# A change to a kernel

A Trainium2 kernel in Tile. Each change is traced through the code before it is run; then its result is given, and at the end why.

## The inputs

From the reference program:

~~~python
D_MODEL = 1024
BATCH = 1
SEQ = 512
DEPTH = 1
SSD_EXPAND = 2
SSD_D_INNER = SSD_EXPAND * D_MODEL
SSD_HEAD_DIM = 64
SSD_N_HEADS = SSD_D_INNER // SSD_HEAD_DIM
SSD_N_GROUPS = 4
SSD_D_STATE = 128
SSD_CONV = 4
SSD_CHUNK = 128
SSD_CONV_DIM = SSD_D_INNER + 2 * SSD_N_GROUPS * SSD_D_STATE
ATT_HEAD_DIM = 64
ATT_N_HEADS = D_MODEL // ATT_HEAD_DIM
ATT_N_KV = 4
ATT_WINDOW = 128
ATT_BLOCK = 128
ATT_SCALE = ATT_HEAD_DIM ** -0.5
ROPE_THETA = 500000.0
ROPE_DIM = ATT_HEAD_DIM // 4
MOE_N_GROUPS = 8
MOE_EXPERTS_PER_GROUP = 8
MOE_N_EXPERTS = MOE_N_GROUPS * MOE_EXPERTS_PER_GROUP
MOE_TOP_K = 2
MOE_D_FF = 256
MOE_BLOCK = 128
RMS_EPS = 1e-6
COL_Z = SSD_D_INNER
COL_XBC = SSD_CONV_DIM
COL_DT = SSD_N_HEADS
COL_Q = ATT_N_HEADS * ATT_HEAD_DIM
COL_K = ATT_N_KV * ATT_HEAD_DIM
COL_V = ATT_N_KV * ATT_HEAD_DIM
COL_GATE = D_MODEL
IN_COLS = COL_Z + COL_XBC + COL_DT + COL_Q + COL_K + COL_V + 2 * COL_GATE
DEPTH_2 = 2
N_META = 16
BLOCK_Q = 128
SB_HEADS = 16
EPS = 1e-6
def setup_inputs(seed=0):
    out = dict(first_inputs(seed))
    for name, value in second_inputs(seed + 1).items():
        if name != "x":
            out[name + "_2"] = value
    return out
def setup_inputs(seed=0):
    import zlib
    import numpy as np
    out = dict(_drawn_inputs(seed))
    spreads = {}
    factors = {'ssd_norm_g': 2.845,
     'q_norm_g': 8.0,
     'k_norm_g': 7.701,
     'sinks': 64.0,
     'b_router_group': 4.063,
     'b_router_expert': 4.328,
     'kv_norm_g_2': 2.823,
     'kv_k_norm_g_2': 6.59,
     'b_norm_g_2': 5.737,
     'b_q_norm_g_2': 5.703,
     'b_subln_g_2': 3.027}
    for name, (base, spread) in spreads.items():
        noise = np.random.default_rng([zlib.crc32(name.encode()), seed]).standard_normal(out[name].shape)
        drawn = base * np.exp(spread * noise) if base else spread * noise
        out[name] = __import__('jax').numpy.asarray(drawn.astype(out[name].dtype))
    for name, factor in factors.items():
        out[name] = (out[name] * factor).astype(out[name].dtype)
    return out
~~~

## The kernel

This version passes the check below. Parts that the changes do not touch are left out, as marked.

~~~python
import math
from contextlib import ExitStack
import numpy as np
import concourse.bass as bass
import concourse.tile as tile
from concourse import mybir
F32 = mybir.dt.float32
F32R = mybir.dt.float32r
BF16 = mybir.dt.bfloat16
I32 = mybir.dt.int32
AF = mybir.ActivationFunctionType
ALU = mybir.AluOpType
# ... lines 13 to 49 left out
class K:
# ... lines 51 to 56 left out
    def setup(self):
        tc, ctx, nc = self.tc, self.ctx, self.nc
        self.cp = ctx.enter_context(tc.tile_pool(name="cst", bufs=1))
        self.st = ctx.enter_context(tc.tile_pool(name="st", bufs=1))
        self.gp = ctx.enter_context(tc.tile_pool(name="gp", bufs=1))
        self.ps = ctx.enter_context(tc.tile_pool(name="ps", bufs=1, space=PSUM))
        self.dr = ctx.enter_context(tc.tile_pool(name="dr", bufs=1, space=DRAM))
# ... lines 64 to 71 left out
        self.xs = ExitStack()
        self.xp = self.xs.enter_context(tc.tile_pool(name="xp", bufs=1, side="right"))
# ... lines 74 to 79 left out
    def S(self, dt=F32, name="s"):
        return self.act.tile([128, self.slot], dt, tag="s", bufs=self.NS, name=name)
    def P(self, tag="m", bufs=6, name="pm"):
        return self.ps.tile([128, 512], F32, tag=tag, bufs=bufs, name=name)
    def pin(self, ins):
        return self.tc.keep_in_program_order(ins)
    @property
    def PV(self):
        k = self
        class Pinned:
            def __getattr__(self, name):
                f = getattr(k.nc.vector, name)
                return lambda *a, **kw: k.pin(f(*a, **kw))
# ... lines 93 to 98 left out
        return self.P(tag="d", bufs=2, name="pd")
    def load(self, src, w):
        nc = self.nc
        raw = self.st.tile([128, 2112], F32, tag="raw", bufs=self.NRAW, name="raw")
        nc.sync.dma_start(raw[:, :w], src)
        return raw
    def load_split(self, src, w, K=8, raw=None, g=None):
        nc = self.nc
        raw = self.load(src, w) if raw is None else raw
        if g is not None:
            for x in (slice(0, K // 2), slice(K // 2, K)):
                r3 = raw[:, :w].rearrange("p (k c) -> p k c", k=K)[:, x]
                nc.gpsimd.tensor_tensor(r3, r3, g[:, x].unsqueeze(2).to_broadcast([128, K // 2, w // K]), op=ALU.mult)
        h = self.st.tile([128, 2112], F32R, tag="wh", bufs=self.NSPL, name="wh")
        l = self.st.tile([128, 2112], F32R, tag="wl", bufs=self.NSPL, name="wl")
        for x in (slice(0, w // 2), slice(w // 2, w)):
            nc.scalar.activation(h[:, x], raw[:, x], AF.Copy)
            nc.vector.tensor_tensor(l[:, x], raw[:, x], h[:, x].bitcast(F32), op=ALU.subtract)
        return h[:, :w].rearrange("p (k c) -> p k c", k=K), l[:, :w].rearrange("p (k c) -> p k c", k=K)
    def split(self, src, w=T1, scale=None, eng="v"):
        nc = self.nc
        h, l = self.S(F32R, name="xh"), self.S(F32R, name="xl")
        self.split_to(h[:, :w], l[:, :w], src, scale)
        return h, l
    def split_to(self, h, l, src, scale=None):
        nc = self.nc
        if scale is None:
            nc.scalar.activation(h, src, AF.Copy)
            nc.vector.tensor_tensor(l, src, h.bitcast(F32), op=ALU.subtract)
        else:
# ... lines 129 to 141 stand in the diff
            self.nc.vector.tensor_copy(out, in_)
        else:
            self.nc.scalar.activation(out, in_, AF.Copy)
    def rsqrt(self, out, ss, scale, n, name="rs", rows=128):
        nc = self.nc
        v = self.sm.tile([128, 80], F32, tag="rsv", bufs=2, name=name + "v")[0:rows, :n]
        y = self.sm.tile([128, 80], F32, tag="rsy", bufs=2, name=name + "y")[0:rows, :n]
        t = self.sm.tile([128, 80], F32, tag="rst", bufs=2, name=name + "t")[0:rows, :n]
# ... lines 150 to 163 left out
    def weave(self, main, fills, per_step):
        due = 0.0
        for w in main:
            due = min(due, 4.0) + (per_step if per_step is not None else w)
            while due > 0 and fills:
                c = next(fills[0], None)
                if c is None:
                    fills.pop(0)
                else:
                    due -= c
    def rest(self, fills):
        for f in fills:
            for _ in f:
                pass
# ... lines 178 to 181 left out
    def block1_body(self):
# ... lines 183 to 186 left out
        for t in range(4):
            xt.append([self.S(name="xa")[:, :512] for _ in range(2)])
# ... lines 189 to 228 left out
        self.rest([self.dense_x(conv, 0, 4, raw0)])
        cs = self.sincos(posi)
        dq = [[self.S(name="dq") for _ in range(3)] for _ in range(4)]
        dtr = sm.tile([128, 4, 32], F32, name="dtr")
        for u in range(6):
            w = 264 if u < 4 else 256
            src = I["w_dq264"][u] if u < 4 else I["w_dq256"][u - 4]
            wh, wl = self.load_split(src, 8 * w)
            for t in range(4):
                p = self.PD()
                ts = slice(t * 128, (t + 1) * 128)
                self.mm3(p[:, :w], lambda k: hh[k][:, ts], lambda k: hl[k][:, ts], lambda k: wh[:, k], lambda k: wl[:, k])
# ... lines 241 to 246 left out
        fills = [self.dense_x(conv, 4, 12), self.dense_z(0, 4)]
        self.weave(self.swa(dq, qkg, snk, cs), fills, None)
        self.rest(fills)
        acc = [[None] * 2 for _ in range(4)]
        ya = [[None] * 2 for _ in range(4)]
        del hh, hl
        fills = [self.dense_z(4, 8), self.dense_g()]
        self.wide = 1
        self.weave(self.ssd(dskT, sgT, acc, ya, fills), fills, None)
        self.wide = 2
        self.rest(fills)
        x2 = [[self.S(name="x2") for _ in range(2)] for _ in range(4)]
        th = [[self.S(name="th")[:, :512] for _ in range(2)] for _ in range(4)]
# ... lines 260 to 276 left out
        step = 0
        for _ in self.ssd_out(3, self.last_norm, acc):
            n, t = step // 4, step % 4
# ... lines 280 to 282 left out
            step += 1
            if step == 6:
# ... lines 285 to 287 left out
        for n in range(4):
            wh, wl = self.load_split(I["w_out"][n], 2048)
# ... lines 290 to 292 left out
            for t in range(4):
                ts = slice(t * 128, (t + 1) * 128)
                p = self.PD()
                self.mm3(p[:, :256], lambda k: mh[k][:, ts], lambda k: ml[k][:, ts], lambda k: wh[:, k], lambda k: wl[:, k])
                d = x2[t][n // 2][:, (n % 2) * 256:(n % 2 + 1) * 256]
                nc.vector.tensor_tensor(d, p[:, :256], d, op=ALU.add)
                if n == 3:
                    if t == 2:
                        lg = [self.logits(q, x2[2 * q:2 * q + 2], N) for q in range(2)]
                        next(lg[0])
                    n2 = self.norm2(t, x2[t], N)
                    next(n2)
                    if t == 3:
                        next(lg[1])
                    self.rest([n2])
        self.h2_split(N, 0, 4)
        next(lg[0])
        next(lg[1])
        self.rest(lg)
        self.W0 = self.expert_w(0)
        self.wide = 0
    def norm2_prep(self):
# ... lines 315 to 317 left out
        N = dict(g2=[self.S(name="g2")[:, :512] for _ in range(2)], h2={})
# ... lines 319 to 321 left out
        wr = [self.S(name="wr")[:, :288] for _ in range(2)]
# ... lines 323 to 326 left out
        for i, w in enumerate(N["wr"]):
# ... lines 328 to 335 left out
    def norm2(self, t, x2, N):
# ... lines 337 to 346 left out
        N["h2"][t] = [self.S(name="h2")[:, :512] for _ in range(2)]
# ... lines 348 to 350 left out
    def h2_split(self, N, t0, t1):
        nc = self.nc
        for t in range(t0, t1):
            for h in N["h2"][t]:
                hi, lo = self.X("h2h"), self.X("h2l")
                self.h2[0].append(hi)
                self.h2[1].append(lo)
                x = nc.scalar.activation(hi, h, AF.Copy)
                if t == 3:
                    self.pin(x)
                (nc.vector if t == 3 else nc.gpsimd).tensor_tensor(lo, h, hi.bitcast(F32), op=ALU.subtract)
# ... lines 362 to 397 left out
    def router(self):
        nc, pool, rt, CAP = self.nc, self.mt, self.rt, self.CAP
        lg = self.lg
        V = nc.vector
        T = lambda shape, name, dt=F32: rt.tile(shape, dt, name=name)
        K = lambda shape, name, dt=F32: pool.tile(shape, dt, name=name)
# ... lines 404 to 412 left out
        V.tensor_reduce(el, el4, axis=AX.X, op=ALU.add)
        v1, oh1, f1 = self.first_max(el, 8, "a")
        el2 = T([128, 4, 8], "el2")
        V.scalar_tensor_tensor(el2, oh1, NEG, el, op0=ALU.mult, op1=ALU.add)
        v2, oh2, f2 = self.first_max(el2, 8, "b")
        oh = T([128, 4, 8], "oh12")
        V.tensor_tensor(oh, oh1, oh2, op=ALU.add)
# ... lines 420 to 440 left out
        jk = lambda: self.mp.tile([128, 512], F32, tag="lo", bufs=2, name="jk").rearrange("p (k t e) -> p k t e", k=2, t=4)
# ... lines 442 to 453 left out
        V.tensor_scalar(slot, rank, float(CAP), 8192.0, op0=ALU.is_ge, op1=ALU.mult)
        V.tensor_tensor(eid, eid, rank, op=ALU.add)
        V.tensor_tensor(slot, slot, eid, op=ALU.add)
# ... lines 457 to 460 left out
        V = self.PV
# ... lines 462 to 465 left out
        V.tensor_tensor(sta, cum, cnt, op=ALU.subtract)
# ... lines 467 to 473 left out
        V.tensor_reduce(pg, e, axis=AX.X, op=ALU.add)
        V.reciprocal(pg, pg)
        V.tensor_scalar(s, e2, 1.0, None, op0=ALU.add)
        V.reciprocal(s, s)
        gw = self.gw = [K([128, 4], "gw0"), K([128, 4], "gw1")]
        V.tensor_tensor(gw[0], s, pg, op=ALU.mult)
        V.tensor_tensor(gw[1], gw[0], e2, op=ALU.mult)
        ab = []
        for k in range(2):
            for t in range(4):
                A, B = [rt.tile([128, n], F32, tag="A" + x, bufs=8, name="A" + x) for x, n in (("a", CAP), ("b", 64))]
# ... lines 485 to 498 left out
        V.tensor_tensor(pos, pos, rank, op=ALU.add)
    def moe(self):
        nc, tc, I, CAP = self.nc, self.tc, self.I, self.CAP
        V = nc.vector
        pool = tc.tile_pool
        with pool(name="mt", bufs=1) as self.mt, pool(name="mr", bufs=1) as self.mr, pool(name="mp", bufs=1) as self.mp, ExitStack() as ys:
# ... lines 505 to 528 left out
            W = self.W0
            old = None
            xg = self.xgs[0]
            for e in range(64):
                g, i = divmod(e, GE)
                A = (xg[:, :, i], W)
# ... lines 535 to 541 left out
                if e < 63:
                    W = self.expert_w(e + 1)
# ... lines 544 to 569 left out
                old = sg
# ... lines 571 to 589 left out
        V = self.PV
# ... lines 591 to 595 left out
        V = nc.vector
# ... lines 597 to 608 left out
    def combine_begin(self, hT):
        nc, I = self.nc, self.I
        V = nc.vector
        with self.tc.tile_pool(name="x2p", bufs=1, side="right") as xp:
            prow = self.mp.tile([128, 4, 256], F32R, tag="perm", bufs=2, name="prow").rearrange("p a b -> p (a b)").bitcast(F32)
            for k in range(2):
                pr = self.P()
                for t in range(4):
                    A = xp.tile([128, 128], F32, tag="dg", bufs=2, name="dg")
# ... lines 618 to 649 left out
    def combine(self, hT, PT):
        nc = self.nc
        V = nc.vector
        with self.tc.tile_pool(name="cb", bufs=1, side="right") as cb:
# ... lines 654 to 674 left out
    def overflow(self):
        nc, tc, I, CAP = self.nc, self.tc, self.I, self.CAP
        NB, NM = 1024 // CAP + 1, 511 // CAP + 1
        V = nc.vector
        pa, tab, ph, pq, py, po = [self.P() for _ in range(6)]
# ... lines 680 to 682 left out
        xt = self.mp.tile([128, 512], F32, tag="lo", bufs=2, name="oxt")[:, :8 * CAP]
        idx = self.c[:, C_IOTA:C_IOTA + 64]
        with tc.If(self.full > CAP):
            with tc.tile_pool(name="ov", bufs=1) as ov:
# ... lines 687 to 713 left out
                for k in range(2):
# ... lines 715 to 725 left out
                    for t in range(4):
                        A = ov.tile([128, CAP], F32, tag="oA", bufs=2, name="oA")
# ... lines 728 to 736 left out
                with tc.For_i(0, n, 1) as i:
# ... lines 738 to 745 left out
                    for k, (bp, pp) in enumerate(places):
                        V.tensor_scalar(inb[k], bp, ci, None, op0=ALU.is_equal)
                        for t in range(4):
                            A = perm[t] if k == 0 else ov.tile([128, CAP], F32, tag="oA", bufs=2, name="oA")
# ... lines 750 to 780 left out
        for _ in range(n):
# ... lines 782 to 796 left out
    def expert_w(self, e):
        nc = self.nc
        first = e == 0
        W = []
# ... lines 801 to 816 left out
    def expert_l(self, e, p):
        nc, mp, CAP = self.nc, self.mp, self.CAP
        V = nc.vector
        lo = mp.tile([128, 512], F32, tag="lo", bufs=2, name="lo")[0:CAP]
# ... lines 821 to 826 left out
    def expert_t(self, sg, last=False):
# ... lines 828 to 842 left out
        py = self.P()
# ... lines 844 to 958 left out
        self.oT = {}
# ... lines 960 to 973 left out
    def swa_scores(self, dq, qT, kT, kv, n, mask, snk):
        nc, sm = self.nc, self.sm
        k0 = 0 if n else 128
        nk = 256 - k0
        ks = slice((n - 1) * 128 + k0, (n + 1) * 128)
        qs = slice(n * 128, (n + 1) * 128)
        pp = []
        for par in range(2):
            p = self.P()
            pp.append(p)
            for i in range(2):
                h = 4 * kv + 2 * i + par
                lo = 64 * par
# ... lines 987 to 1028 left out
    def swa_values(self, dq, kv, n, w):
        nc = self.nc
        qs = slice(n * 128, (n + 1) * 128)
# ... lines 1032 to 1044 left out
    def dense_x(self, conv, u0, u1, raws=()):
# ... lines 1046 to 1055 left out
        for u in range(u0, u1):
            wh, wl = self.load_split(self.I["w_xbc"][u], 2048, raw=raws.pop(0) if raws else None)
# ... lines 1058 to 1067 left out
    def dense_z(self, u0, u1):
        nc = self.nc
        z_d = self.z_d
        for u in range(u0, u1):
            wh, wl = self.load_split(self.I["w_z"][u], 2048)
            for i in range(2):
                p = self.PD()
                cs = slice(i * 128, (i + 1) * 128)
# ... lines 1076 to 1081 left out
    def dense_g(self):
        nc = self.nc
        gate_d = self.gate_d
        for which in range(2):
            for n in range(4):
                wh, wl = self.load_split(self.I["w_gate_in"][4 * which + n], 2048)
# ... lines 1088 to 1096 left out
    def attn_out(self, ya):
# ... lines 1098 to 1110 left out
        for n in range(4):
            wh, wl = self.load_split(self.I["w_attn_out"][n], 2048)
            for t in range(4):
# ... lines 1114 to 1120 left out
                cs = slice((n % 2) * 256, (n % 2 + 1) * 256)
                nc.vector.scalar_tensor_tensor(ya[t][n // 2][:, cs], th[t][:, cs], 1.0, p[:, :256], op0=ALU.add, op1=ALU.mult)
                yield 1
    def ssd_out(self, g, st, acc):
        nc = self.nc
        yh, yl, rg = st["yh"], st["yl"], st["rg"]
        for n in range(2):
            wh, wl = self.load_split(self.I["w_ssd_out"][2 * g + n], 2048)
            wh = wh.rearrange("p (k a) c -> p k (a c)", a=2)
            wl = wl.rearrange("p (k a) c -> p k (a c)", a=2)
# ... lines 1131 to 1157 left out
    def conv_tile(self, wh, wl, i, cw):
        nc = self.nc
        p = self.PD()
        cs = slice(i * 128, (i + 1) * 128)
        self.mm3(p, lambda k: wh[:, k, cs], lambda k: wl[:, k, cs], lambda k: self.hh[k][:, :512], lambda k: self.hl[k][:, :512])
        x = self.S(name="cx")
        nc.gpsimd.memset(x[:, 0:3], 0.0)
        nc.scalar.activation(x[:, 3:515], p, AF.Copy)
# ... lines 1166 to 1174 left out
    def ssd(self, dskT, sgT, acc, ya, fills):
        todo = norm = None
        G, bc = self.ssd_load(0), self.ssd_bc(0, 0)
        for g in range(4):
            for c in range(4):
                A = self.ssd_a(g, c, G)
# ... lines 1181 to 1183 left out
                if c == 3:
                    G["z"] = [self.S(name="z")[:, :512] for _ in range(4)]
# ... lines 1186 to 1193 left out
                if c == 1 and g:
                    self.ssd_rms(norm)
                    fills.append(self.ssd_out(g - 1, norm, acc))
                if g == 3 and c == 2:
                    fills.append(self.attn_out(ya))
                if todo is not None:
                    yield from self.ssd_b(*todo)
                    if todo[1] == 3:
                        norm = self.ssd_norm(todo[0], todo[2], sgT)
                todo = (g, c, G, A, dskT)
                if c == 3 and g < 3:
                    G = Gn
        yield from self.ssd_b(*todo)
        self.last_norm = self.ssd_norm(3, todo[2], sgT)
    def ssd_load(self, g):
        nc = self.nc
        BT, CT, Bk = self.S(name="BT"), self.S(name="CT"), self.S(name="Bk")
        xs = [self.S(name="xs") for _ in range(4)]
        nc.sync.dma_start(BT[:, :512], self.xbc_d[16 + g])
        nc.sync.dma_start(CT[:, :512], self.xbc_d[20 + g])
        for i in range(4):
            nc.sync.dma_start(xs[i][:, :512], self.xbc_d[4 * g + i])
        nc.sync.dma_start(Bk[:, :512], self.bk_d[g])
        return dict(BT=BT, CT=CT, Bk=Bk, xs=xs, prev=None)
# ... lines 1218 to 1224 left out
    def ssd_a(self, g, c, G):
# ... lines 1226 to 1230 left out
        A = {}
        p = self.P()
        for i in range(4):
            nc.tensor.transpose(p[:, i * 128:(i + 1) * 128], G["xs"][i][:, ct], self.ident)
# ... lines 1235 to 1262 left out
    def ssd_b(self, g, c, G, A, dskT):
# ... lines 1264 to 1268 left out
        py = self.P()
# ... lines 1270 to 1278 left out
        if c < 3:
            pst = self.P()
            nc.tensor.matmul(pst, lhsT=G["Bk"][:, ct], rhs=A["xde"], start=True, stop=True)
            new = self.S(name="prev")[:, :512]
            if prev is None:
                nc.scalar.activation(new, pst, AF.Copy)
            else:
                nc.gpsimd.tensor_tensor(v8(new), v8(prev), self.cdec[:, c, js].unsqueeze(2).to_broadcast([128, 8, 64]), op=ALU.mult)
                nc.vector.tensor_tensor(new, new, pst, op=ALU.add)
            G["prev"] = new
        for i in range(4):
            x = G["xs"][i][:, ct]
            nc.vector.scalar_tensor_tensor(x, x, dskT[:, 4 * g + i:4 * g + i + 1],
                                           py[:, i * 128:(i + 1) * 128], op0=ALU.mult, op1=ALU.add)
    def ssd_norm(self, g, G, sgT):
# ... lines 1294 to 1296 left out
        for i in range(4):
            y = G["xs"][i][:, :512]
# ... lines 1299 to 1302 left out
            if sq is None:
# ... lines 1304 to 1311 left out
    def ssd_rms(self, st):
        nc, sm = self.nc, self.sm
        sq = st.pop("sq")
# ... lines 1315 to 1320 left out
        st["rg"] = rg
# ... lines 1322 to 1327 left out
    H = ((0, 256), (256, 528))
    HX = ((16, 272), (272, 528))
    def block2_body(self, hT):
# ... lines 1331 to 1333 left out
        ge = cp.tile([128, 128], F32R, name="ge")
        lt = cp.tile([128, 128], F32R, name="ltr")
        nc.scalar.activation(ge, self.c[:, C_GE:C_GE + 128], AF.Copy)
        nc.scalar.activation(lt, self.c[:, C_LT:C_LT + 128], AF.Copy)
        self.ge, self.lt = ge, lt
        self.tc.keep_in_program_order(nc.scalar.preload_act_table_set("natural_log_exp_and_others"))
        with self.tc.tile_pool(name="la", bufs=1) as self.la:
# ... lines 1341 to 1343 left out
        with self.tc.tile_pool(name="wtp", bufs=1) as self.wtp:
            hT, N = self.layer_b(N, gcol["b_norm_g"], gcol["kv_norm_g"], gcol["mlp_g1"])
        self.mlp(hT, N, 1)
    def norm_begin(self, g, d=None, cols=(0, T2)):
        return {"g": g, "d": d, "xs": ([], []), "acc": [None, None], "cols": slice(*cols)}
    def norm_tile(self, N, k, h):
        nc = self.nc
        c = N["cols"]
        if N["d"] is not None:
# ... lines 1353 to 1357 left out
        if N["acc"][x] is None:
# ... lines 1359 to 1362 left out
    def norm_split(self, N, k, h):
        c = N["cols"]
        xh, xl = self.S(F32R, name="hh"), self.S(F32R, name="hl")
        g = N["g"]
        self.split_to(xh[:, c], xl[:, c], h[:, c], None if g is None else g[:, k:k + 1])
        N["xs"][0].append(xh)
        N["xs"][1].append(xl)
    def norm_end(self, N, tiles, row=True):
        nc, sm = self.nc, self.sm
        V = nc.vector
# ... lines 1373 to 1376 left out
        if row:
            v, y, t = self.S(name="rmv"), self.S(name="rb"), self.S(name="rmt")
            for a, b in self.H:
# ... lines 1380 to 1392 left out
        for i, (a, b) in enumerate(tiles):
            nc.tensor.matmul(pc[0:b - a, i:i + 1], lhsT=acc[:, a:b], rhs=self.ones[:, 0:1], start=True, stop=True)
        full = [i for i, (a, b) in enumerate(tiles) if b - a == 128]
        V.tensor_copy(ss[:, full[0]:full[-1] + 1], pc[:, full[0]:full[-1] + 1])
        for i, (a, b) in enumerate(tiles):
            if i not in full:
                V.tensor_copy(ss[0:b - a, i:i + 1], pc[0:b - a, i:i + 1])
        self.rsqrt(rc, ss, 1.0 / D, n)
        return y, rc
    def proj_T(self, W, xs, i, spans, done):
        wh, wl = W
        xh, xl = xs
# ... lines 1405 to 1413 stand in the diff
        a, b = tile_
        p = self.PD()
        self.mm3(p[0:b - a, :256], lambda k: xh[k][:, a:b], lambda k: xl[k][:, a:b], lambda k: wh[:, k], lambda k: wl[:, k])
        done(p[0:b - a, :256])
    KB = [(0, 128), (128, 256), (256, 384), (384, 512), (512, 528)]
    def layer_a(self, hT, g, g1):
        V = self.nc.vector
        h_d = self.H_d("h_d")
        N = self.norm_begin(g, h_d)
        for k in range(8):
            self.norm_tile(N, k, hT[k])
        xs = N["xs"]
        self.o_d = self.dr.tile([8, 128, 528], F32, name="o_d")
        r = {}
        def late():
            r["k"], r["c"] = self.norm_end(N, self.KB)
            r["q"] = self.S(name="rq")
            V.tensor_scalar(r["q"], r["k"], 0.125, None, op0=ALU.mult)
# ... lines 1432 to 1455 stand in the diff
        self.wide = 2
        N = self.norm_begin(g1)
        self.rest([self.out_proj(self.I["a_w_o"], 6, 8, [x[0] for x in o], [x[1] for x in o], ho["h"], self.H, 0, hT, N)])
        self.wide = 0
        return hT, N
    def load_o(self, k):
        o = self.S(name="oTr")
        self.nc.sync.dma_start(o, self.o_d[k])
        return self.split(o, w=528)
    def out_early(self, h_d, ho):
        o = [self.load_o(k) for k in range(6)]
        yield 1
        ho["h"] = [self.unspill(h_d, k, self.S(name="hS")) for k in range(8)]
        yield from self.out_proj(self.I["a_w_o"], 0, 6, [x[0] for x in o], [x[1] for x in o], ho["h"], self.H, 0)
    def H_d(self, name):
        return self.dr.tile([8, 128, 528], F32, name=name)
    def H8(self, name="hT"):
        return self.hp.tile([128, T2], F32, tag="h", bufs=8, name=name)
    def unspill(self, d, k, h):
        self.nc.sync.dma_start(h, d[k])
        return h
    def out_proj(self, src, k0, k1, xh, xl, hT, spans, off, out=None, N=None):
        V = self.nc.vector
        for u in range(4):
            wh, wl = self.load_split(src[u][:, 256 * k0:256 * k1], 256 * (k1 - k0), k1 - k0)
            for i in range(2):
                h = hT[2 * u + i]
                d = (out or hT)[2 * u + i]
# ... lines 1484 to 1494 stand in the diff
            W = self.load_split(self.I["a_w_qkv"][base + hg], 2048)
            out[nm] = []
            for i in range(2):
                t = self.H8(nm + "T")
                out[nm].append(t)
                def done(s, p):
                    if r:
                        V.tensor_tensor(t[:, s[0]:s[1]], p, r[nm][:, s[0]:s[1]], op=ALU.mult)
                    else:
                        self.evac(t[:, s[0]:s[1]], p)
                yield from self.proj_T(W, xs, i, self.H, done)
            if not r:
# ... lines 1507 to 1512 stand in the diff
        for b, tl in enumerate(self.KB):
            n = tl[1] - tl[0]
            def done(p):
                h, l = [out["v"][b][0:n, x] for x in range(2)]
                self.split_to(h, l, p.rearrange("p (h d) -> p h d", h=4), rc[0:n, b:b + 1])
            self.proj_tok(W, xs, tl, done)
            yield 1
    def sb_split(self, S, j):
        nc = self.nc
        a, o = slice(64 * (j % 2), 64 * (j % 2) + 64), slice(64 - 64 * (j % 2), 128 - 64 * (j % 2))
        q, k = S["q"][j // 2], S["k"][j // 2]
        qs, ks = [self.la.tile([128, T2], F32R, tag="qk", bufs=7, name=x) for x in ("qs", "ks")]
        if j % 2 == 0:
            S["kl"] = self.la.tile([128, T2], F32R, tag="qk", bufs=7, name="kl")
        kl = S["kl"]
        nc.scalar.activation(qs[a], q[a], AF.Copy)
        nc.gpsimd.tensor_tensor(qs[o], q[a], qs[a].bitcast(F32), op=ALU.subtract)
        nc.scalar.activation(ks[a], k[a], AF.Copy)
# ... lines 1531 to 1546 stand in the diff
        lo = 64 * (j % 2)
        k0, k1 = self.KB[b]
        nk, n = k1 - k0, T2 - k0
        qs, ks, kl = S["qk", j]
        st = 0 if b < 2 else 256
        z, t = self.S(name="zs"), self.S(name="zt")
        sh, sl = self.S(F32R, name="sph"), self.S(F32R, name="spl")
        pad = k0 - st
        mask = self.c[0:nk, C_SBM:C_SBM + nk]
        spans = [(k0, 256), (256, 528)] if b < 2 else [(k0, 528)]
# ... lines 1557 to 1564 stand in the diff
                x = a + nk
            if x < e:
                V.tensor_copy(z[0:nk, x - st:e - st], p[0:nk, x - w0:e - w0])
        zz, tt = z[0:nk, pad:pad + n], t[0:nk, pad:pad + n]
        V.tensor_scalar(tt, zz, 40.0, None, op0=ALU.min)
        nc.scalar.activation(tt, tt, AF.Exp)
        nc.scalar.activation(tt, tt, AF.Ln, bias=1.0)
        V.tensor_tensor(tt, tt, zz, op=ALU.max)
        if pad:
            nc.gpsimd.memset(sh[0:nk, 0:pad].bitcast(F32), 0.0)
            nc.gpsimd.memset(sl[0:nk, 0:pad].bitcast(F32), 0.0)
        self.split_to(sh[0:nk, pad:pad + n], sl[0:nk, pad:pad + n], tt)
        S["a", j, b] = (z, sh, sl, st, pad, nk, n)
    def sb_b(self, S, head, b):
        nc = self.nc
        V = nc.vector
        hg, j = head
# ... lines 1582 to 1597 stand in the diff
        zh, zl = self.S(F32R, name="zh"), self.S(F32R, name="zl")
        if pad:
            nc.gpsimd.memset(zh[0:nk, 0:pad].bitcast(F32), 0.0)
            nc.gpsimd.memset(zl[0:nk, 0:pad].bitcast(F32), 0.0)
        zc = slice(pad, pad + n)
# ... lines 1603 to 1623 stand in the diff
        last = layer == 1
        tl = [(16 + 128 * i, 144 + 128 * i) for i in range(4)]
        xs = N["xs"]
        spans = self.HX if last else self.H
        off = spans[0][0]
        w = spans[-1][1] - off
        N1 = None if last else self.norm_begin(None, self.H_d("h_d"))
        self.wide = 2
        for c in range(4):
            hid = ([], [])
            for u in range(4):
                W = self.load_split(I["mlp_w_in"][layer, 4 * c + u], 2048)
                for i in range(2):
# ... lines 1637 to 1640 left out
                    def done(s, p):
                        a, b = s[0] - off, s[1] - off
                        nc.scalar.activation(r[:, a:b], p, AF.Relu)
                        V.scalar_tensor_tensor(r[:, a:b], p, 0.0, r[:, a:b], op0=ALU.max, op1=ALU.mult)
                    for _ in self.proj_T(W, xs, i, spans, done):
                        pass
                    self.split_to(h[:, :w], l[:, :w], r[:, :w])
                if c == 0 and u == 1:
                    rb, rc = self.norm_end(N, tl, not last)
                    del N
                    if last:
                        V.tensor_tensor(rc, rc, rc, op=ALU.mult)
                    else:
# ... lines 1654 to 1656 left out
                        acc = [self.S(name="acc") for _ in range(8)]
                if last and c == 0 and u == 2:
                    acc = [[self.S(name="acc")[:, :512] for _ in range(2)] for _ in range(4)]
                    for t, (a, b) in enumerate(tl):
# ... lines 1661 to 1665 left out
            if c == 3:
                del xs
            for u in range(4):
                W = self.load_split(I["mlp_w_out"][layer, 4 * c + u], 2048)
                if last:
                    for t in range(4):
                        d = acc[t][u // 2][:, (u % 2) * 256:(u % 2) * 256 + 256]
                        def done(p):
                            V.scalar_tensor_tensor(d, p, rc[:, t:t + 1], d, op0=ALU.mult, op1=ALU.add)
                        self.proj_tok(W, hid, (128 * t, 128 * t + 128), done)
                        if c == 3 and u % 2:
                            nc.sync.dma_start(self.O[128 * t:128 * t + 128, 512 * (u // 2):512 * (u // 2) + 512], acc[t][u // 2])
                else:
                    for i in range(2):
                        k = 2 * u + i
                        d, h = acc[k], hT[k]
                        def done(s, p):
                            x = slice(*s)
                            if c == 0:
                                self.evac(d[:, x], p)
                            elif c < 3:
                                V.tensor_tensor(d[:, x], p, d[:, x], op=ALU.add)
                            else:
                                V.tensor_tensor(d[:, x], p, r2[:, x], op=ALU.mult)
                        for _ in self.proj_T(W, hid, i, spans, done):
                            pass
# ... lines 1692 to 1700 left out
    def layer_b(self, N, bg, kvg, g1):
        nc, I = self.nc, self.I
        V = nc.vector
        xs, h_d = N["xs"], N["d"]
# ... lines 1705 to 1712 left out
        V.tensor_scalar(qg, qg, 0.125, None, op0=ALU.mult)
        qT = [self.H8("qT")[:, :512] for _ in range(8)]
        kT = [self.S(name="kT") for _ in range(8)]
        vt = [[None] * 2 for _ in range(5)]
        def q_half(half):
            tk = []
            return (self.qk_proj(I["b_w_q"], half, xs, self.XT[1:], tk, bg),
                    self.qk_prep(tk, self.XT[1:], half, r, qg, qT, 1, 16))
        def k_half(half, late=None):
            tk = []
            return (self.qk_proj(I["kv_w"], half, xs, self.XT, tk, kvg, late),
                    self.qk_prep(tk, self.XT, half, r, kg, kT, 0, 0))
        def both(a, b):
            for x in a:
                next(b, None)
# ... lines 1728 to 1730 left out
        self.rest([proj])
        proj, prep2 = q_half(0)
        self.rest([both(proj, prep), both(self.v_tok(0, xs, r, vt, kvg), prep2)])
        proj, prep = k_half(1)
        proj2, prep2 = q_half(1)
        fills = [self.v_tok(1, xs, r, vt, kvg), proj, both(proj2, prep), both(self.v_tok(2, xs, r, vt, kvg), prep2),
                 self.v_tok(3, xs, r, vt, kvg)]
        names = list(fills)
        oh, ol = [], []
        ho = []
        def need(g):
            while g in fills:
                self.rest([fills.pop(0)])
        def out_early():
            for k in range(8):
                ho.append(self.unspill(h_d, k, self.H8() if k < 4 else self.S(name="hS")))
            yield from self.out_proj(I["b_w_o"], 0, 4, oh, ol, ho, ((0, 256), (256, 512)), 16)
        def attn():
            todo, outs = [], []
            def step():
                h, i, w = todo.pop(0)
                self.diff_T(h, i, w)
                if i == 3:
                    need(names[(None, 0, 3, 4)[h // 2]] if h // 2 else None)
                    outs.append(self.diff_out(h, vt, sg, oh, ol))
                    next(outs[-1])
            def norm():
                if outs and next(outs[0], 1):
                    outs.pop(0)
                    if len(oh) == 4:
                        fills.append(out_early())
            for h in range(8):
                if h == 4:
                    need(names[3])
                for i in range(4):
                    todo.append((h, i, self.diff_scores(h, i, qT[h], kT[h], lam)))
                    yield 1.6 if h < 4 else 0.8
                    norm()
                    if len(todo) > 4:
                        step()
            while todo:
                step()
# ... lines 1773 to 1777 left out
        self.weave(attn(), fills, None)
        self.rest(fills)
        hT = [ho[k] if k < 4 else self.H8() for k in range(8)]
        self.wide = 2
        N = self.norm_begin(g1, cols=(16, T2))
        self.rest([self.out_proj(I["b_w_o"], 4, 8, oh[4:], ol[4:], ho, ((0, 256), (256, 512)), 16, hT, N)])
        self.wide = 0
        return hT, N
    def v_tok(self, u, xs, r, vt, g):
        V = self.nc.vector
        rc = r["c"]
        W = self.load_split(self.I["kv_w"][4 + u], 2048, g=g)
        for b, tl in enumerate(self.XT):
# ... lines 1791 to 1793 left out
            def done(p):
                V.tensor_scalar(vt[b][u // 2][0:n, (u % 2) * 256:(u % 2) * 256 + 256], p, rc[0:n, b:b + 1], None, op0=ALU.mult)
            self.proj_tok(W, xs, tl, done)
# ... lines 1797 to 1799 left out
        V = nc.vector
# ... lines 1801 to 1806 left out
        V.tensor_reduce(s, pr, axis=AX.X, op=ALU.add)
# ... lines 1808 to 1810 left out
        V.tensor_scalar(lam, lam, init, None, op0=ALU.add)
# ... lines 1812 to 1814 left out
    def qk_proj(self, wsrc, half, xs, tiles, tk, g, late=None):
        for b in tiles:
            tk.append(self.S(name="tk")[:, :512])
        for u in range(2):
            W = self.load_split(wsrc[2 * half + u], 2048, g=g)
            for b, tl in enumerate(tiles):
                n = tl[1] - tl[0]
                def done(p):
                    self.evac(tk[b][0:n, u * 256:u * 256 + 256], p)
                self.proj_tok(W, xs, tl, done)
                yield 1
            if u == 0 and late is not None:
                late()
    def qk_prep(self, tk, tiles, half, r, gain, outT, rc0, shift):
        nc, sm = self.nc, self.sm
        V = nc.vector
# ... lines 1831 to 1838 left out
        for b, tl in enumerate(tiles):
# ... lines 1840 to 1859 left out
    def diff_scores(self, h, i, qT, kT, lam):
        nc, sm = self.nc, self.sm
        V = nc.vector
# ... lines 1863 to 1871 left out
        for x, (a, b) in enumerate(spans):
            e = max(b, a + 256)
            for m in range(2):
                lo = 64 * m
                p = ps[m, x] = self.P()
                nc.tensor.matmul(p[:, :e - a], lhsT=qT[lo:lo + 64, i * 128:(i + 1) * 128], rhs=kT[lo:lo + 64, a:e], start=True, stop=True)
# ... lines 1878 to 1886 left out
        pr = [self.S(name="pr") for _ in range(2)]
        for m in range(2):
            for x, (a, b) in enumerate(spans):
# ... lines 1890 to 1899 left out
    def diff_T(self, h, i, w):
# ... lines 1901 to 1904 left out
        qs = slice(i * 128, (i + 1) * 128)
# ... lines 1906 to 1914 left out
        V = nc.vector
# ... lines 1916 to 1933 left out
        V.tensor_tensor(t, r, r, op=ALU.mult)
        V.scalar_tensor_tensor(t, sq, -0.5, t, op0=ALU.mult, op1=ALU.mult)
        V.scalar_tensor_tensor(r, t, 1.5, r, op0=ALU.add, op1=ALU.mult)
        V.tensor_tensor(r, o, r, op=ALU.mult)
# ... lines 1938 to 1941 left out
def units(w, width=256):
    K, N = w.shape
# ... lines 1944 to 2019 left out
~~~

## The check

Each version is built for the chip and then run in the instruction-level simulator with its race detector on. The run must end, and the outputs must be finite and agree with the reference within bounds. A version can fail by a data race, a semaphore race, a deadlock, NaN or inf, wrong values, a read of memory that it has not written, or a refusal by the build. The simulator fills memory that was never written with NaN and refuses most reads of bytes that still belong to an earlier tile. Tile gives a tile its slot at its first write; tiles of one tag take their slots in the order in which the code first writes them, while other ready work may be reordered; a deadlock over slots is found when the kernel is built.

## Change 1, to the kernel above

~~~diff
--- before.py
+++ after.py
@@ -129,13 +129,22 @@
             nc.scalar.activation(h, src, AF.Copy, scale=scale)
             nc.vector.scalar_tensor_tensor(l, src, scale, h.bitcast(F32), op0=ALU.mult, op1=ALU.subtract)
     def mm3(self, out, ah, al, bh, bl, K=8, start=True, stop=True):
-        nc = self.nc
+        for _ in self.mm3s(out, ah, al, bh, bl, K, K, start, stop):
+            pass
+    def mm3s(self, out, ah, al, bh, bl, K, step, start=True, stop=True):
         n = 3 * K
         i = 0
         for k in range(K):
             for a, b in ((ah, bh), (ah, bl), (al, bh)):
-                nc.tensor.matmul(out, lhsT=a(k), rhs=b(k), start=start and i == 0, stop=stop and i == n - 1)
+                self.mm(out, lhsT=a(k), rhs=b(k), start=start and i == 0, stop=stop and i == n - 1)
                 i += 1
+            if k % step == step - 1:
+                yield
+    ppe = False
+    def mm(self, *a, **kw):
+        x = self.nc.tensor.matmul(*a, **kw)
+        if self.ppe:
+            self.pin(x)
     def evac(self, out, in_):
         self.evac_n += 1
         if self.evac_n % 2:
@@ -1405,9 +1414,10 @@
         cs = slice(i * 128, (i + 1) * 128)
         for a, b in spans:
             p = self.PD()
-            self.mm3(p[:, :b - a], lambda k: wh[:, k, cs], lambda k: wl[:, k, cs], lambda k: xh[k][:, a:b], lambda k: xl[k][:, a:b])
-            done((a, b), p[:, :b - a])
-            yield 1
+            for x, _ in enumerate(self.mm3s(p[:, :b - a], lambda k: wh[:, k, cs], lambda k: wl[:, k, cs], lambda k: xh[k][:, a:b], lambda k: xl[k][:, a:b], 8, 4)):
+                if x:
+                    done((a, b), p[:, :b - a])
+                yield 0.5
     def proj_tok(self, W, xs, tile_, done):
         wh, wl = W
         xh, xl = xs
@@ -1432,24 +1442,26 @@
         sets = [{} for _ in range(4)]
         self.rest([self.qkv(0, xs, r, sets[0], late)])
         del hT, N
-        todo = None
         ho = {}
-        for hg in range(4):
-            if hg < 3:
-                fills = [self.qkv(hg + 1, xs, r, sets[hg + 1])]
-            else:
+        heads = [(hg, j) for hg in range(4) for j in range(4)]
+        fills = []
+        self.ppe = True
+        self.late_v = None
+        for t in range(17):
+            hg, j = heads[t] if t < 16 else (4, 0)
+            if j == 0:
+                self.rest(fills)
+                if hg < 3:
+                    fills = [self.qkv(hg + 1, xs, r, sets[hg + 1])]
+            if hg == 3 and j == 0:
                 del xs
                 r.clear()
-                fills = []
-            for j in range(4):
-                nxt = (hg, j)
-                if hg == 3 and j == 1:
-                    fills = [self.out_early(h_d, ho)]
-                self.weave(self.sb_pair(sets, todo, nxt), fills, 0.75)
-                todo = nxt
-            if hg < 3:
-                self.rest(fills)
-        self.weave(self.sb_pair(sets, todo, None), fills, 1.0)
+            if hg == 3 and j == 1:
+                fills = [self.out_early(h_d, ho)]
+            self.weave(self.sb_pair(sets, heads[t - 1] if t else None, heads[t] if t < 16 else None, heads[t + 1] if t < 15 else None), fills, 0.6)
+        self.late_v()
+        self.late_v = None
+        self.ppe = False
         self.rest(fills)
         o = [self.load_o(k) for k in (6, 7)]
         hT = [self.H8() for _ in range(8)]
@@ -1484,11 +1496,13 @@
                 cs = slice(i * 128, (i + 1) * 128)
                 for a, b in spans:
                     p = self.PD()[:, :b - a]
-                    self.mm3(p, lambda k: wh[:, k, cs], lambda k: wl[:, k, cs], lambda k: xh[k][:, a:b], lambda k: xl[k][:, a:b], K=k1 - k0)
+                    for x, _ in enumerate(self.mm3s(p, lambda k: wh[:, k, cs], lambda k: wl[:, k, cs], lambda k: xh[k][:, a:b], lambda k: xl[k][:, a:b], k1 - k0, (k1 - k0) // 2)):
+                        if not x:
+                            yield 0.0625 * (k1 - k0)
                     V.tensor_tensor(d[:, a + off:b + off], p, h[:, a + off:b + off], op=ALU.add)
                     if b == spans[-1][1] and N is not None:
                         self.norm_tile(N, 2 * u + i, d)
-                    yield 1
+                    yield 0.0625 * (k1 - k0)
     def qkv(self, hg, xs, r, out, late=None):
         V = self.nc.vector
         for nm, base in (("q", 0), ("k", 4)):
@@ -1507,6 +1521,7 @@
                 late()
                 for t in out[nm]:
                     V.tensor_tensor(t, t, r[nm], op=ALU.mult)
+        out["ready"] = True
         W = self.load_split(self.I["a_w_qkv"][8 + hg], 2048)
         out["v"] = [self.S(F32R, name="v")[:, :512].rearrange("p (h x d) -> p x h d", h=4, x=2) for _ in self.KB]
         rc = r["c"]
@@ -1531,16 +1546,24 @@
         nc.scalar.activation(ks[o], k[a], AF.Copy)
         nc.gpsimd.tensor_tensor(kl[a], k[a], ks[a].bitcast(F32), op=ALU.subtract)
         S["qk", j] = qs, ks, kl
-    def sb_pair(self, sets, old, new):
-        if new is not None:
+    def sb_pair(self, sets, old, new, nxt):
+        if new is not None and ("qk", new[1]) not in sets[new[0]]:
             self.sb_split(sets[new[0]], new[1])
         for b in (4, 3, 2, 1, 0):
+            v = None
+            if old is not None:
+                v = self.sb_b(sets[old[0]], old, b)
+                next(v)
             if new is not None:
                 self.sb_a(sets[new[0]], new[1], b)
-                yield 1
-            if old is not None:
-                self.sb_b(sets[old[0]], old, b)
-                yield 1
+            if b == 2 and nxt is not None and "ready" in sets[nxt[0]]:
+                self.sb_split(sets[nxt[0]], nxt[1])
+            yield 1
+            if self.late_v is not None:
+                self.late_v()
+                self.late_v = None
+            if v is not None:
+                self.late_v = next(v)
     def sb_a(self, S, j, b):
         nc = self.nc
         V = nc.vector
@@ -1557,8 +1580,8 @@
         for a, e in spans:
             w0 = a if b == 4 else max(st if a < 256 else 256, min(a, e - 256))
             p = self.P()
-            nc.tensor.matmul(p[0:nk, :e - w0], lhsT=ks[:, k0:k1], rhs=qs[:, w0:e], start=True, stop=False)
-            nc.tensor.matmul(p[0:nk, :e - w0], lhsT=kl[lo:lo + 64, k0:k1], rhs=qs[lo:lo + 64, w0:e], start=False, stop=True)
+            self.mm(p[0:nk, :e - w0], lhsT=ks[:, k0:k1], rhs=qs[:, w0:e], start=True, stop=False)
+            self.mm(p[0:nk, :e - w0], lhsT=kl[lo:lo + 64, k0:k1], rhs=qs[lo:lo + 64, w0:e], start=False, stop=True)
             x = a
             if a == k0:
                 V.tensor_tensor(z[0:nk, a - st:a - st + nk], p[0:nk, a - w0:a - w0 + nk], mask, op=ALU.add)
@@ -1582,16 +1605,15 @@
         z, sh, sl, st, pad, nk, n = S.pop(("a", j, b))
         if b == 4:
             self.R = [self.P(), self.P()]
-            self.o = [self.P(), self.P()]
-        R, o = self.R, self.o
+        R = self.R
         vv = S["v"][b][0:nk, :, j]
         halves = ((0, 0, 256), (1, 256, 528)) if b < 2 else ((1, 256, 528),)
         first = {4: (1,), 1: (0,)}.get(b, ())
         last = b == 0
         for i, a, e in halves:
             for x, m in enumerate((sh, sl)):
-                nc.tensor.matmul(R[i][:, :e - a], lhsT=self.ge[0:nk], rhs=m[0:nk, a - st:e - st],
-                                 start=i in first and x == 0, stop=x == 1, skip_group_check=True)
+                self.mm(R[i][:, :e - a], lhsT=self.ge[0:nk], rhs=m[0:nk, a - st:e - st],
+                        start=i in first and x == 0, stop=x == 1, skip_group_check=True)
         for i, a, e in halves:
             x = max(a, self.KB[b][0])
             V.tensor_tensor(z[0:nk, x - st:e - st], z[0:nk, x - st:e - st], R[i][0:nk, x - a:e - a], op=ALU.subtract)
@@ -1603,21 +1625,28 @@
         nc.scalar.activation(z[0:nk, zc], z[0:nk, zc], AF.Exp)
         nc.scalar.activation(zh[0:nk, zc], z[0:nk, zc], AF.Copy)
         nc.gpsimd.tensor_tensor(zl[0:nk, zc], z[0:nk, zc], zh[0:nk, zc].bitcast(F32), op=ALU.subtract)
+        yield
         if not last:
             for i, a, e in halves:
                 for x, m in enumerate((sh, sl)):
-                    nc.tensor.matmul(R[i][:, :e - a], lhsT=self.lt[0:nk], rhs=m[0:nk, a - st:e - st], start=False, stop=False, skip_group_check=True)
-        for i, a, e in halves:
-            for x in (1, 0) if last else (0, 1):
-                nc.tensor.matmul(o[i][0:64 if x else 128, :e - a], lhsT=vv[:, 0] if x else vv, rhs=(zh, zl)[x][0:nk, a - st:e - st],
-                                 start=i in first and not x, stop=last and not x, skip_group_check=True)
-        if last:
-            oT = self.S(name="oT")
-            for i, (a, e) in enumerate(self.H):
-                nc.scalar.activation(oT[0:64, a:e], o[i][64:128, :e - a], AF.Copy)
-                V.tensor_tensor(oT[0:64, a:e], o[i][0:64, :e - a], oT[0:64, a:e], op=ALU.add)
-            h = 4 * hg + j
-            nc.sync.dma_start(self.o_d[h // 2, 64 * (h % 2):64 * (h % 2) + 64], oT[0:64])
+                    self.mm(R[i][:, :e - a], lhsT=self.lt[0:nk], rhs=m[0:nk, a - st:e - st], start=False, stop=False, skip_group_check=True)
+        def values():
+            if b == 4:
+                self.o = [self.P(), self.P()]
+            o = self.o
+            for i, a, e in halves:
+                for x in (1, 0) if last else (0, 1):
+                    self.mm(o[i][0:64 if x else 128, :e - a], lhsT=vv[:, 0] if x else vv, rhs=(zh, zl)[x][0:nk, a - st:e - st],
+                            start=i in first and not x, stop=last and not x, skip_group_check=True)
+            if last:
+                oT = self.S(name="oT")
+                for i, (a, e) in enumerate(self.H):
+                    nc.scalar.activation(oT[0:64, a:e], o[i][64:128, :e - a], AF.Copy)
+                    V.tensor_tensor(oT[0:64, a:e], o[i][0:64, :e - a], oT[0:64, a:e], op=ALU.add)
+                h = 4 * hg + j
+                nc.sync.dma_start(self.o_d[h // 2, 64 * (h % 2):64 * (h % 2) + 64], oT[0:64])
+                self.o = None
+        yield values
     def mlp(self, hT, N, layer):
         nc, I = self.nc, self.I
         V = nc.vector
~~~

### Trace

1. The hunks, in order.
   - `mm3` becomes a wrapper over the generator `mm3s`; the new `mm` pins matmuls while `ppe` is set. PSUM outputs are unchanged.
   - `proj_T` runs in two half-K steps on one bank from `self.PD()`, yielding 0.5 each time.
   - `layer_a` loops over t = 0..16, with `late_v`, step 0.6 and `self.rest(fills)` at each j == 0.
   - `out_proj` yields in two halves.
   - `qkv` sets `out["ready"]`.
   - `sb_pair` emits the first part of `sb_b`, then `sb_a`, an early `sb_split` (tag "qk", bufs=7), a yield, the postponed values, and then the rest of `sb_b`.
   - `sb_a` uses `self.mm` in place of `nc.tensor.matmul`.
   - `sb_b` becomes a generator. The `o` matmuls, `oT` and the store to `o_d` move into the closure `values`.

2. `mm3s`: the wrapper passes step = K, so it yields once, and the `for ... pass` drains it. In `proj_T` K = 8 and step = 4, so yields come at k = 3 and k = 7. `if x: done(...)` fires only at x = 1, after matmul i = 23 with stop. For `out_proj` early, K = 6 and step = 3 give two yields. Late, K = 2 and step = 1 give yields at k = 0 and k = 1. The add follows the loop in both cases. Does the lambdas' late binding bite? `a`, `b` and `cs` change only after the inner generator has ended, so each slice is the intended one. The arithmetic is unchanged.

3. A half-open group in a "d" bank now spans yields. Can another group clear its bits? Other matmuls issued meanwhile go to `self.P()` tiles of tag "m" (6 banks) or to the second "d" bank. The Trainium skill's PSUM page says a start clears only its own 2 KiB bank on the quadrants written, so the half-finished sum survives.

4. Closure state in `sb_b`: `values` captures b, vv, zh, zl, halves, first, last, hg and j of one generator frame, and each call makes a new frame. `self.o` is looked up at call time. The order at a head change is: values(b=0, head h) sets `self.o = None` in the next pair's b = 4 step, and values(b=4, head h+1) creates two banks one step later. No mixing of heads in `o`.

5. PSUM count for tag "m" at a head change: `o` of the old head holds 2, the new `R` takes up to 2, and the `sb_a` score tiles take up to 2. The old `R` was last read by the VectorE subtract in the first part of b = 0, which needs no later PE instruction. So 6 banks suffice, and pinned PE order makes no cycle here.

6. Tag "qk", bufs=7: at b == 2 with `new` at odd j, live tiles are qs, ks, kl of the current head and qs, ks, kl of the next, 6 in all. With `new` at even j, the next head shares kl: 5. `("qk", new[1]) not in ...` prevents a second split. This fits.

7. Tag "s": five pending blocks hold z, sh, sl = 15. In a step, the old b adds zh, zl, the previous step's zh, zl are still held by `late_v`, z frees, and `sb_a` adds z, t, sh, sl: 15 + 2 + 2 - 1 + 4 = 22, against 20 before. `NS` stands in left-out lines, so this cannot be decided.

8. `fills` and `self.rest`: at t = 4, 8 and 12 the old qkv is drained before its set is used. At t = 12 the exhausted generator stays in the list, and `next(fills[0], None)` pops it. At t = 16, hg = 4 and j = 0, so `out_early` is fully drained before the last pair. That needs only heads 0..11. Are those twelve heads stored when it begins?

9. `out_early` starts with `o = [self.load_o(k) for k in range(6)]`, and `load_o` issues `nc.sync.dma_start(o, self.o_d[k])`. Row k = 5 holds head 10 in partitions 0..63 and head 11 in 64..127, by `self.o_d[h // 2, 64 * (h % 2):...]`.

10. Run t = 12: old = heads[11] = (2, 3), new = heads[12] = (3, 0). At b = 0: `next(v)` gives the first part for head 11; then `sb_a`; then `yield 1`; then the postponed b = 1 values; then `self.late_v = next(v)`, which is head 11's values(b = 0). The generator ends with that closure stored and not called. The store of head 11 exists only inside it.

11. Run t = 13: hg = 3, j = 1, so `fills = [self.out_early(h_d, ho)]`. `weave` asks `sb_pair` for its first item. At b = 4 it emits the first part of `sb_b` for head 12 and `sb_a` for head 13, then reaches `yield 1`. The call `self.late_v()` stands after that yield. `weave` now has due = 0 + 0.6 > 0 and calls `next(fills[0], None)`, so all six loads are written into the program. Only on resuming does `sb_pair` call `self.late_v()`, which emits head 11's `o` matmuls, `oT` and the store into `o_d[5, 64:128]`.

12. Does anything else put the store first? Dependencies follow access history in code order, so the load of `o_d[5]` precedes the store and the store becomes a write after a read. `o_d` is a fresh `self.dr` tile, and its only printed writer is the store in `values`. `pin` covers matmuls only. The old code ran `sb_b(..., 0)` for head 11 completely inside the previous `weave`, before `out_early` existed. So partitions 64..127 of `o_d[5]` are read unwritten on every schedule.

13. Consequence: if the load is not refused first, `self.split(o, w=528)` takes the NaN fill into the matmuls of `out_proj(..., 0, 6, ...)`, and from there into every column of `hT`. The later loads of rows 6 and 7 come after the final `self.late_v()` and are in order.

14. Weighing: the slot count of step 7 is a possible build deadlock, but it rests on an unseen `NS`. The load of head 11's half of `o_d[5]` before its only store is certain. The forecast is a read of never-written DRAM, which would otherwise surface as NaN. That makes G first, with E as the neighbouring label.

Verdict before the run: it reads memory that it has not written, or goes out of bounds (chance of passing: 4 in 100).

### Result

The version produced NaN or inf.

~~~text
NonfiniteError: o_d_15121 has 33792 nan elements, 50%
~~~

## Trying a fix

Step 11 of the trace found this fault. The 33792 NaN elements of `o_d_15121` are 64 * 528, half of the 128 by 528 row `o_d[5]`: head 11's partitions 64..127, loaded by `load_o(5)` before the postponed `values` stores them.

~~~diff
--- before.py
+++ after.py
@@ -1458,4 +1458,6 @@
                 r.clear()
             if hg == 3 and j == 1:
+                self.late_v()
+                self.late_v = None
                 fills = [self.out_early(h_d, ho)]
             self.weave(self.sb_pair(sets, heads[t - 1] if t else None, heads[t] if t < 16 else None, heads[t + 1] if t < 15 else None), fills, 0.6)
~~~

At t = 13 `late_v` holds head 11's b = 0 closure, so its store now precedes all six loads; the `None` keeps `sb_pair` from calling it twice. Rows 0 to 5 are then complete. Head 11's `o`, zh and zl are released earlier, with no added live slots or banks. The pinned matmul order changes at that one point, and a fault hidden behind the NaN stays possible; both weigh little. Chance of passing: 88 in 100.

The patched version passed the check.

The run confirms that storing head 11 before `out_early` begins removes the NaN; the patched version was not run on a chip. It cures the fault: the load now follows its store in the code. It gives up the postponement of one closure, whose matmuls no longer follow head 12's first part and head 13's scores at b = 4. Starting `out_early` at j == 2 would also place the store first; that was not run.

## Why change 1 failed

The rule is that of Tile, not of the chip: dependencies follow the order in which the code writes the accesses. A load written before its store gets no edge from it, and the store only waits as a write after a read. The kernel before the change ran `sb_b` for head 11 whole in an earlier `weave`, before `out_early` existed. By the code a chip would also load stale DRAM bytes (not run).

The trace in hindsight. The forecast was right in its cause; the check reported it as NaN, the neighbour that step 14 named. Steps 10 and 11 decided it. Step 12's "`pin` covers matmuls only" is false against the code: `h2_split` pins an activation and `PV` pins vector calls, though the pin added here in `mm` does cover only matmuls. Step 8's claim that at t = 4, 8 and 12 the old `qkv` is drained before its set is used is too strong. At b == 2 of t = 3, 7 and 11 `sb_split` may already read the next set's q and k once `"ready"` is there, and only the v part is sure to wait for the drain; this has no bearing on the failure. Step 7 rested on `NS` in left-out lines. Its count of 22 against 20 recounts correctly, and the run reached the simulator, so no slot deadlock stopped the build. Step 13's spread into `hT` is not shown by the message. The patched version passed with head 11's closure called before `out_early` is set up, which bears out the order of events in steps 10 and 11.

To carry over. When a change defers a store into a closure run after a `yield`, find all code that can run before the closure is called, the generators that a driver can advance at the `yield` among it, and check that none emits first an access that has to come after one of the closure's, such as a load of the bytes that it stores.
